# A change to a kernel

A Trainium2 kernel in Tile. Each change is traced through the code before it is run; then its result is given, and at the end why.

## The reference

~~~python
import math
import jax, jax.numpy as jnp
from jax import lax
import numpy as np
D_MODEL = 1024
BATCH = 1
SEQ = 512
DEPTH = 1
MIX_WIDTH = D_MODEL
POOL_WIDTH = MIX_WIDTH // 2
SGU_WIDTH = MIX_WIDTH - POOL_WIDTH
POOL_WINDOWS = (2, 4, 8, 16)
N_POOL_GROUPS = len(POOL_WINDOWS)
POOL_GROUP_DIM = POOL_WIDTH // N_POOL_GROUPS
SGU_HEADS = 4
SGU_HEAD_DIM = SGU_WIDTH // SGU_HEADS
SGU_CHUNK = 128
IN_WIDTH = POOL_WIDTH + 2 * SGU_WIDTH
PEER_HEADS = 8
PEER_N_KEYS = 128
PEER_N_EXPERTS = PEER_N_KEYS * PEER_N_KEYS
PEER_D_QUERY = 256
PEER_D_HALF = PEER_D_QUERY // 2
PEER_TOPK = 16
PEER_TOKEN_BLOCK = 128
NORM_EPS = 1e-6
kernel_name = "hybrid_pool_sgu_peer_block"
def _rmsnorm(x, g):
    xf = x.astype(jnp.float32)
    inv = lax.rsqrt(jnp.mean(xf * xf, axis=-1, keepdims=True) + NORM_EPS)
    return (xf * inv).astype(x.dtype) * g
def _layernorm(x, g, b):
    xf = x.astype(jnp.float32)
    mu = jnp.mean(xf, axis=-1, keepdims=True)
    var = jnp.mean(jnp.square(xf - mu), axis=-1, keepdims=True)
    return ((xf - mu) * lax.rsqrt(var + NORM_EPS)).astype(x.dtype) * g + b
def _pool_mixer(p, w_pool, pool_scale):
    B, S, _ = p.shape
    pg = p.reshape(B, S, N_POOL_GROUPS, POOL_GROUP_DIM)
    cs = jnp.cumsum(pg.astype(jnp.float32), axis=1)
    t = jnp.arange(S)
    means = []
    for g, win in enumerate(POOL_WINDOWS):
        c = cs[:, :, g]
        lag = jnp.pad(c, ((0, 0), (win, 0), (0, 0)))[:, :S]
        cnt = jnp.minimum(t + 1, win).astype(jnp.float32)[None, :, None]
        means.append((c - lag) / cnt)
    mean = jnp.stack(means, axis=2)
    d = (mean - pg.astype(jnp.float32)).astype(p.dtype)
    out = jnp.einsum('bsgc,gcd->bsgd', d, w_pool) * pool_scale
    return out.reshape(B, S, POOL_WIDTH)
def _spatial_gating(u, v, ln_g, ln_b, w_s, b_s):
    B, S, _ = u.shape
    nc = S // SGU_CHUNK
    u = u.reshape(B, nc, SGU_CHUNK, SGU_HEADS, SGU_HEAD_DIM)
    v = v.reshape(B, nc, SGU_CHUNK, SGU_HEADS, SGU_HEAD_DIM)
    v = _layernorm(v, ln_g, ln_b)
    mask = jnp.tril(jnp.ones((SGU_CHUNK, SGU_CHUNK), dtype=bool))
    w = jnp.where(mask[None], w_s, jnp.zeros_like(w_s))
    mixed = jnp.einsum('hts,bnshc->bnthc', w, v) + b_s.T[None, None, :, :, None]
    return (u * mixed).reshape(B, S, SGU_WIDTH)
def _peer(h, w_q, keys, u_tab, v_tab):
    B, S, D = h.shape
    T = B * S
    xs = h.reshape(T // PEER_TOKEN_BLOCK, PEER_TOKEN_BLOCK, D)
    def block(xc):
        q = (xc @ w_q).reshape(PEER_TOKEN_BLOCK, PEER_HEADS, 2, PEER_D_HALF)
        s = jnp.einsum('chpd,pkd->chpk', q, keys)
        s1, i1 = lax.top_k(s[:, :, 0], PEER_TOPK)
        s2, i2 = lax.top_k(s[:, :, 1], PEER_TOPK)
        cand = (s1[..., :, None] + s2[..., None, :]).reshape(PEER_TOKEN_BLOCK, PEER_HEADS, PEER_TOPK * PEER_TOPK)
        cv, ci = lax.top_k(cand, PEER_TOPK)
        a = jnp.take_along_axis(i1, ci // PEER_TOPK, axis=-1)
        b = jnp.take_along_axis(i2, ci % PEER_TOPK, axis=-1)
        expert = (a * PEER_N_KEYS + b).reshape(PEER_TOKEN_BLOCK, PEER_HEADS * PEER_TOPK)
        gate = jax.nn.softmax(cv.astype(jnp.float32), axis=-1).astype(xc.dtype)
        gate = gate.reshape(PEER_TOKEN_BLOCK, PEER_HEADS * PEER_TOPK)
        u_sel = jnp.take(u_tab, expert, axis=0)
        v_sel = jnp.take(v_tab, expert, axis=0)
        act = jax.nn.gelu(jnp.einsum('cd,ckd->ck', xc, u_sel), approximate=False)
        return jnp.einsum('ck,ckd->cd', gate * act, v_sel)
    out = lax.map(block, xs)
    return out.reshape(B, S, D)
def setup_inputs(seed: int = 0) -> dict:
    key = jax.random.key(seed)
    ks = jax.random.split(key, 20)
    f32 = jnp.float32
    L = DEPTH
    def nrm(k, shape, scale):
        return jax.random.normal(k, shape, f32) * scale
    def gain(k, shape):
        return 1.0 + 0.02 * jax.random.normal(k, shape, f32)
    return {
        "x": jax.random.normal(ks[0], (BATCH, SEQ, D_MODEL), f32),
        "norm_mix": gain(ks[1], (L, D_MODEL)),
        "w_in": nrm(ks[2], (L, D_MODEL, IN_WIDTH), D_MODEL ** -0.5),
        "pool_w": nrm(ks[3], (L, N_POOL_GROUPS, POOL_GROUP_DIM, POOL_GROUP_DIM), POOL_GROUP_DIM ** -0.5),
        "pool_scale": gain(ks[4], (L, N_POOL_GROUPS, POOL_GROUP_DIM)),
        "sgu_ln_g": gain(ks[5], (L, SGU_HEADS, SGU_HEAD_DIM)),
        "sgu_ln_b": nrm(ks[6], (L, SGU_HEADS, SGU_HEAD_DIM), 0.02),
        "sgu_w": nrm(ks[7], (L, SGU_HEADS, SGU_CHUNK, SGU_CHUNK), SGU_CHUNK ** -0.5),
        "sgu_b": gain(ks[8], (L, SGU_HEADS, SGU_CHUNK)),
        "out_norm_pool": gain(ks[9], (L, POOL_WIDTH)),
        "out_norm_sgu": gain(ks[10], (L, SGU_WIDTH)),
        "w_out": nrm(ks[11], (L, MIX_WIDTH, D_MODEL), MIX_WIDTH ** -0.5),
        "norm_ffn": gain(ks[12], (L, D_MODEL)),
        "peer_wq": nrm(ks[13], (L, D_MODEL, PEER_HEADS * PEER_D_QUERY), D_MODEL ** -0.5),
        "peer_keys": nrm(ks[14], (L, 2, PEER_N_KEYS, PEER_D_HALF), PEER_D_HALF ** -0.5),
        "peer_u": nrm(ks[15], (L, PEER_N_EXPERTS, D_MODEL), D_MODEL ** -0.5),
        "peer_v": nrm(ks[16], (L, PEER_N_EXPERTS, D_MODEL), PEER_TOPK ** -0.5),
        "norm_final": gain(ks[17], (D_MODEL,)),
    }
def reference(x, norm_mix, w_in, pool_w, pool_scale, sgu_ln_g, sgu_ln_b, sgu_w, sgu_b,
              out_norm_pool, out_norm_sgu, w_out, norm_ffn, peer_wq, peer_keys, peer_u, peer_v,
              norm_final):
    for l in range(DEPTH):
        h = _rmsnorm(x, norm_mix[l])
        z = h @ w_in[l]
        p = z[..., :POOL_WIDTH]
        gz = jax.nn.gelu(z[..., POOL_WIDTH:], approximate=False)
        gu = gz[..., :SGU_WIDTH]
        gv = gz[..., SGU_WIDTH:]
        a_out = _pool_mixer(p, pool_w[l], pool_scale[l])
        b_out = _spatial_gating(gu, gv, sgu_ln_g[l], sgu_ln_b[l], sgu_w[l], sgu_b[l])
        mixed = jnp.concatenate([_rmsnorm(a_out, out_norm_pool[l]),
                                 _rmsnorm(b_out, out_norm_sgu[l])], axis=-1)
        x = x + mixed @ w_out[l]
        h2 = _rmsnorm(x, norm_ffn[l])
        x = x + _peer(h2, peer_wq[l], peer_keys[l], peer_u[l], peer_v[l])
    return _rmsnorm(x, norm_final)
_drawn_inputs = setup_inputs
def setup_inputs(seed=0):
    import zlib
    import numpy as np
    out = dict(_drawn_inputs(seed))
    spreads = {}
    factors = {'norm_mix': 2.708,
     'pool_scale': 13.423,
     'sgu_ln_g': 32.23,
     'sgu_ln_b': 31.297,
     'sgu_b': 24.341,
     'out_norm_pool': 13.339,
     'out_norm_sgu': 12.338,
     'norm_ffn': 14.993,
     'norm_final': 8.3}
    for name, (base, spread) in spreads.items():
        noise = np.random.default_rng([zlib.crc32(name.encode()), seed]).standard_normal(out[name].shape)
        drawn = base * np.exp(spread * noise) if base else spread * noise
        out[name] = __import__('jax').numpy.asarray(drawn.astype(out[name].dtype))
    for name, factor in factors.items():
        out[name] = (out[name] * factor).astype(out[name].dtype)
    return out
~~~

## The kernel

This version passes the check below. Parts that the changes do not touch are left out, as marked.

~~~python
from contextlib import ExitStack
import concourse.bass as bass
import concourse.tile as tile
from concourse import mybir
from concourse._compat import with_exitstack
F32 = mybir.dt.float32
F32R = mybir.dt.float32r
BF16 = mybir.dt.bfloat16
I32 = mybir.dt.int32
U32 = mybir.dt.uint32
AF = mybir.ActivationFunctionType
OP = mybir.AluOpType
AX = mybir.AxisListType
PSUM = bass.MemoryType.PSUM
DRAM = bass.MemoryType.DRAM
P = 128
SEQ = 512
D = 1024
NB = D // P
NT = SEQ // P
HEADS = 8
TOPK = 16
NKEYS = 128
EPS = 1e-6
NEG = -3.0e38
GROUPS = [(0, 1, 16), (1, 1, 8), (2, 1, 5), (3, 1, 4), (4, 1, 3), (5, 3, 2), (8, 8, 1)]
NCAND = sum(m * n for _, m, n in GROUPS)
# ... lines 28 to 39 stand in the diff
@with_exitstack
def hybrid_block(ctx, tc, A):
    nc = tc.nc
    V, S, G, T = nc.vector, nc.scalar, nc.gpsimd, nc.tensor
    ctx.enter_context(tc.manual_schedule())
    def bcast(ap, n):
        return bass.AP(tensor=ap.tensor, offset=ap.offset, ap=[[0, P], [1, n]])
    keep = ctx.enter_context(tc.tile_pool(name="keep", bufs=1))
    strm = ctx.enter_context(tc.tile_pool(name="strm", bufs=1))
    dram = ctx.enter_context(tc.tile_pool(name="dram", bufs=1, space=DRAM))
    def kt(shape, dt, name):
        return keep.tile(shape, dt, name=name)
    units = []
    for i in range(12):
# ... lines 54 to 61 stand in the diff
        if i and i % 2 == 0:
# ... lines 63 to 72 stand in the diff
        where[k, a] = len(units)
# ... lines 74 to 98 stand in the diff
    def mm(out, l, r, start, stop):
# ... lines 100 to 122 stand in the diff
    ident = kt([P, P], F32, "ident")
# ... lines 124 to 130 stand in the diff
        def et(shape, dt, name, **k):
# ... lines 132 to 140 stand in the diff
        for d in range(NB):
            xr = et([P, SEQ], F32, "xr", bufs=4)
            nc.sync.dma_start(xr, A["xT"][:, d])
            if d % 2 == 0:
                load_to(d // 2 + 1)
# ... lines 146 to 191 stand in the diff
                    c = slice(j * SEQ, (j + 1) * SEQ)
                    for t in range(NT):
                        s = slice(t * P, (t + 1) * P)
                        mm(pb[t], xhi[:, d, s], wh[:, c], d == 0, False)
                        mm(pb[t], xhi[:, d, s], wl[:, c], False, False)
                        mm(pb[t], xlo[:, d, s], wh[:, c], False, d == NB - 1)
            for t in range(NT):
                evac(t, pb[t])
        gv, pp, gu, dT = e1[:, 0], e1[:, 1], e2[:, 0], e2[:, 1]
        proj(W_IN, lambda t, b: S.activation(gv[:, t], b, AF.Gelu, scale=inv1[:, t:t + 1]))
# ... lines 202 to 211 stand in the diff
        rsqrt(rln, vln, 1.0, ep)
        for t in range(NT):
            for h in range(4):
                s = gv[:, t, h * P:(h + 1) * P]
                V.tensor_scalar(s, s, mv[:, t, h, 0:1], rln[:, t, h:h + 1], op0=OP.subtract,
# ... lines 217 to 275 stand in the diff
                c = slice(j * SEQ, (j + 1) * SEQ)
                for t in range(NT):
                    s = slice(t * P, (t + 1) * P)
                    mm(pb[t], mhi[:, d, s], wh[:, c], k + j == 0, False)
                    mm(pb[t], mhi[:, d, s], wl[:, c], False, False)
                    mm(pb[t], mlo[:, d, s], wh[:, c], False, 2 * k + j == NB - 1)
        for t in range(NT):
            V.tensor_add(x2[t][:, :SEQ], x2[t][:, :SEQ], pb[t])
        split_to(W_OUT + 8)
        wu = [(hi.pop(W_OUT + 4 + k), lo.pop(W_OUT + 4 + k)) for k in range(4)]
        ss2 = et([P, NT], F32, "ss2")
        iv2 = et([P, NT], F32, "iv2")
        hns = {}
        def h2_norm(t):
            S.activation(junk, x2[t], AF.Square, accum_out=ss2[:, t:t + 1])
            rsqrt(iv2[:, t:t + 1], ss2[:, t:t + 1], D, ep)
            hn = h2nat if t == 0 else et([P, D], F32, "hn", bufs=2)
            V.scalar_tensor_tensor(hn, x2[t], iv2[:, t:t + 1], nff, op0=OP.mult, op1=OP.mult)
            hns[t] = hn
        def h2_trans(t):
            hn = hns[t]
            for q in range(2):
                b = bank([P, 4, P])
                for j in range(4):
                    d = 4 * q + j
                    T.transpose(b[:, j], hn[:, d * P:(d + 1) * P], ident)
# ... lines 302 to 308 stand in the diff
                wh, wl = wu[k]
                for j in range(2):
                    d = order[2 * k + j]
                    c = slice(j * SEQ, (j + 1) * SEQ)
# ... lines 313 to 351 stand in the diff
            return mp.tile(shape, dt, name=name, **k)
        iota2 = mt([P, P, 2], BF16, "iota2")
        G.iota(iota2, pattern=[[1, P], [0, 2]], base=0, channel_multiplier=0,
               allow_small_or_imprecise_dtypes=True)
        abT = mt([P, 2, TB, P], BF16, "abT")
        gT = mt([P, 3, TB, P], BF16, "gT")
        with tc.tile_pool(name="qp", bufs=1, side="right") as qp:
            def qt(shape, dt, name, **k):
                return qp.tile(shape, dt, name=name, **k)
            ef = qt([P, NT, HEADS, TOPK], F32, "ef")
            cv = qt([P, NT, HEADS, TOPK], F32, "cv")
            keysT = qt([P, 2, P], F32, "keysT")
            G.dma_start(keysT, A["keysT"])
            iock = qt([P, NCAND, TOPK], BF16, "iock")
            G.iota(iock, pattern=[[1, NCAND], [0, TOPK]], base=0, channel_multiplier=0,
                   allow_small_or_imprecise_dtypes=True)
            qTs = {}
            def q_unit(i):
                wh, wl = use(where["q", i])
                b = bank([P, SEQ])
                for d in range(NB):
                    e = slice(d * P, (d + 1) * P)
# ... lines 374 to 376 left out
                qTs[i] = qt([P, SEQ], F32, "qT", bufs=2, tag="qT")
                S.activation(qTs[i], b, AF.Copy)
            def top16(jobs):
                for v, ix, x, y in jobs:
                    V.max(v[:, 0:8], x)
                for v, ix, x, y in jobs:
                    V.max_index(ix[:, 0:8], v[:, 0:8], x)
                for v, ix, x, y in jobs:
                    V.match_replace(y, v[:, 0:8], x, NEG)
                for v, ix, x, y in jobs:
                    V.max(v[:, 8:16], y)
                for v, ix, x, y in jobs:
                    V.max_index(ix[:, 8:16], v[:, 8:16], y)
            val, idx = {}, {}
            def score_unit(i):
                h, p = divmod(i, 2)
                b = bank([P, NT, P])
                q = qTs.pop(i)
                for t in range(NT):
                    mm(b[:, t], q[:, t * P:(t + 1) * P], keysT[:, p], True, True)
                sc = qt([P, NT, P], F32, "sc", bufs=2, tag="sc")
                S.activation(sc, b, AF.Copy)
# ... lines 399 to 406 stand in the diff
                for i0, m, n in GROUPS:
                    sh = [P, NT, m, n]
                    ov = out[:, :, o:o + m * n].rearrange("p t (m n) -> p t m n", n=n)
                    eng.tensor_tensor(ov, a[:, :, i0:i0 + m, None].to_broadcast(sh),
                                      b[:, :, None, 0:n].to_broadcast(sh), op=OP.add)
                    o += m * n
# ... lines 413 to 426 stand in the diff
                eqs = []
                for t in range(0, NT, 2):
                    eq = qt(sh, BF16, "eq", bufs=2)
                    V.tensor_tensor(eq, iock[:, None].to_broadcast(sh),
# ... lines 431 to 436 stand in the diff
                        G.tensor_tensor(ml, eq, ce[:, t:t + 2, :, None].to_broadcast(sh), op=OP.mult)
                        sums.append((ef[:, t:t + 2, h], ml))
                pool_part.append(on_pool)
            pool_part, sums = [], []
            def flush():
                while sums:
# ... lines 443 to 467 stand in the diff
            V.tensor_reduce(sm, cv, AX.X, OP.add)
            V.reciprocal(rc, sm)
            gate = qt([P, NT, P], F32, "gate", bufs=2, tag="qT")
            V.tensor_mul(gate.rearrange("p t (h k) -> p t h k", k=TOPK), cv,
                         rc[:, :, :, None].to_broadcast([P, NT, HEADS, TOPK]))
            e2 = ef.rearrange("p t h k -> p t (h k)")
            ei = qt([P, NT, P], I32, "ei", bufs=2, tag="sc")
            V.tensor_copy(ei, e2)
            V.tensor_copy(eA, ei[:, 0])
            V.tensor_copy(gA, gate[:, 0])
            ai = qt([P, 2, NT, P], I32, "ai", bufs=2, tag="ml")
            V.tensor_scalar(ai[:, 0], ei, 7, None, op0=OP.arith_shift_right)
            V.tensor_scalar(ai[:, 1], ei, NKEYS - 1, None, op0=OP.bitwise_and)
            af = qt([P, 2, NT, P], F32, "af", bufs=2, tag="ml")
            V.tensor_copy(af, ai)
            gr = qt([P, TB, P], F32, "gr", bufs=2, tag="qT")
            for k in range(3):
                b = bank([P, TB, P])
                for t in range(TB):
                    T.transpose(b[:, t], gate[:, t + 1] if k == 2 else af[:, k, t + 1], ident)
                S.activation(gr if k == 2 else abT[:, k], b, AF.Copy)
            V.tensor_copy(gT[:, 0], gr)
            V.tensor_sub(gr, gr, gT[:, 0])
            V.tensor_copy(gT[:, 1], gr)
            V.tensor_sub(gT[:, 2], gr, gT[:, 1])
        sp = ctx2.enter_context(tc.tile_pool(name="sp", bufs=1, side="right"))
        sh = [P, UG // 2, P, 2]
# ... lines 495 to 501 stand in the diff
                ob = sp.tile(sh, BF16, name="ob", bufs=2)
# ... lines 503 to 527 stand in the diff
            nc.sync.dma_start(gts[g], gd[:, :, g * 128:(g + 1) * 128].rearrange("g b x -> b g x"))
        chi, clo = {}, {}
        def c_prep(a):
            if a >= NKEYS:
                return
            g, r = divmod(a, 4)
            if r == 0:
                if g + 1 < NKEYS // 4:
                    g_load(g + 1)
            c = lt([P, NBT], F32, "c", bufs=2)
            V.tensor_mul(c.rearrange("p (g t) -> p g t", t=32),
                         gl.pop(a).rearrange("p (g t) -> p g t", t=32),
                         gts[g][:, :, r * 32:(r + 1) * 32])
            chi[a] = lt([P, NBT], F32R, "chi", bufs=2)
            clo[a] = lt([P, NBT], F32R, "clo", bufs=2)
            S.activation(chi[a], c, AF.Copy)
            V.tensor_sub(clo[a], c, chi[a].bitcast(F32))
        acc = [[bank([P, SEQ]) for _ in range(2)] for _ in range(TB)]
        def v_block(a):
            vh, vl = use(where["v", a])
            ch, cl = chi.pop(a), clo.pop(a)
            f, l = a == 0, a == NKEYS - 1
            for t in range(TB):
                s = slice(t * P, (t + 1) * P)
                for k, (w, r) in enumerate(((ch, vh), (ch, vl), (cl, vh))):
# ... lines 553 to 558 stand in the diff
        NG = 5
        ga = {}
        gpos = [0]
        def gather(k):
            ga[k] = lt([P, D], F32, "ga", bufs=NG)
            tab, col = ("peer_u", k) if k < P else ("peer_v", k - P)
            G.indirect_dma_start(out=ga[k], out_offset=None, in_=A[tab],
                                 in_offset=bass.IndirectOffsetOnAxis(ap=eA[:, col:col + 1], axis=0))
        def a_step():
            k = gpos[0]
            if k >= 2 * P:
                return
            if k == 0:
                for j in range(NG - 1):
                    gather(j)
            gpos[0] += 1
            if k + NG - 1 < 2 * P:
                gather(k + NG - 1)
            g = ga.pop(k)
            if k < P:
                V.scalar_tensor_tensor(scr, g, 1.0, h2nat, op0=OP.mult, op1=OP.mult,
                                       accum_out=actA[:, k:k + 1])
                if k == P - 1:
# ... lines 582 to 604 stand in the diff
        u_block()
# ... lines 606 to 627 stand in the diff
    x = i["x"][0]
    a = {}
    a["x"] = c(x)
# ... lines 631 to 637 stand in the diff
    a["keysT"] = c(i["peer_keys"][0].transpose(2, 0, 1))
    a["sgu_wT"] = c(i["sgu_w"][0].transpose(2, 0, 1))
    a["sgu_bT"] = c(i["sgu_b"][0].T)
    a["pool_wT"] = c(i["pool_w"][0].transpose(1, 0, 2))
    for n in ("sgu_ln_g", "sgu_ln_b", "pool_scale", "out_norm_pool", "out_norm_sgu", "norm_ffn",
              "norm_final"):
        a[n] = c(i[n].reshape(-1))
    u = i["peer_u"][0]
    a["peer_u"] = c(u)
    a["peer_v"] = c(i["peer_v"][0])
    a["uT"] = c(u.reshape(NKEYS, P, NB, P).transpose(0, 3, 2, 1).reshape(NKEYS, P, D))
    a["c_ident"] = np.eye(P, dtype=np.float32)
    a["c_tril"] = np.triu(np.ones((P, P), np.float32))
# ... lines 651 to 653 left out
    for g, w in enumerate((2, 4, 8, 16)):
# ... lines 655 to 676 left out
~~~

## The check

Each version is built for the chip and then run in the instruction-level simulator with its race detector on. The run must end, and the outputs must be finite and agree with the reference within bounds. A version can fail by a data race, a semaphore race, a deadlock, NaN or inf, wrong values, a read of memory that it has not written, or a refusal by the build. The simulator fills memory that was never written with NaN and refuses most reads of bytes that still belong to an earlier tile. Tile gives a tile its slot at its first write; tiles of one tag take their slots in the order in which the code first writes them, while other ready work may be reordered; a deadlock over slots is found when the kernel is built.

## Change 1, to the kernel above

~~~diff
--- before.py
+++ after.py
@@ -28,12 +28,17 @@
 TB = NT - 1
 NBT = TB * P
 NTG = NBT // 32
-NGL = 41
+NGL = 50
 NLAST = 5
-UTAIL = 8
-RAW = 4
+UT1 = 4
+UT2 = 3
+UT3 = 5
+UHEAD = 2
+ATAIL = 0.48
+AEND = 4
+RAW = 3
 HL = 4
-AHEAD = 2
+AHEAD = 3
 UG = 8
 UQ = 1
 GFILL = 1.7
@@ -54,8 +59,8 @@
         units.append(A["w_in"][i])
     for i in range(8):
         units.append(A["w_out"][i])
-    seq, where = [], {}
-    nu = 0
+    seq, where = [("u", k) for k in range(UHEAD)], {}
+    nu = UHEAD
     for i in range(17):
         if i < 16:
             seq.append(("q", i))
@@ -63,10 +68,11 @@
             seq += [("u", nu + k) for k in range(UQ)]
             nu += UQ
     seq += [("u", a) for a in range(nu, NGL)]
-    n_early = len(seq)
+    n_early, nu = len(seq), NGL
     for a in range(NKEYS):
-        if a + NGL < NKEYS:
-            seq.append(("u", a + NGL))
+        if nu < NKEYS:
+            seq.append(("u", nu))
+            nu += 1
         seq.append(("v", a))
     W_IN, W_OUT, W_Q = 0, 12, 20
     for k, a in seq:
@@ -74,25 +80,35 @@
         units.append(A["w_q"][a] if k == "q" else A["uT"][a] if k == "u"
                      else A["peer_v"][a * P:(a + 1) * P])
     raw, hi, lo = {}, {}, {}
-    pos = {"load": 0, "split": 0}
-    lo_on_pool = lambda i: W_Q <= i < W_Q + n_early
+    halves = [slice(0, SEQ), slice(SEQ, D)]
+    after = {}
+    pos = {"load": 0, "split": 0, "ahead": 1}
+    lo_on_pool = lambda i: 1 <= i < W_Q + n_early or i >= len(units) - NGL - 2
     def load_to(n):
         while pos["load"] < min(n, len(units)):
             i = pos["load"]
             raw[i] = strm.tile([P, D], F32, name="raw", bufs=RAW)
-            nc.sync.dma_start(raw[i], units[i])
+            if i:
+                nc.sync.dma_start(raw[i], units[i])
+            else:
+                for c in halves:
+                    nc.sync.dma_start(raw[i][:, c], units[i][:, c])
             pos["load"] += 1
+            for dst, src in after.pop(i, ()):
+                nc.sync.dma_start(dst, src)
     def split_to(n):
         while pos["split"] < min(n, len(units)):
             i = pos["split"]
             load_to(i + 1)
             hi[i] = strm.tile([P, D], F32R, name="hi", bufs=HL)
             lo[i] = strm.tile([P, D], F32R, name="lo", bufs=HL)
-            S.activation(hi[i], raw[i], AF.Copy)
             eng = G if lo_on_pool(i) else V
-            eng.tensor_tensor(lo[i], raw[i], hi[i].bitcast(F32), op=OP.subtract)
+            for c in [slice(0, D)] if i else halves:
+                S.activation(hi[i][:, c], raw[i][:, c], AF.Copy)
+                eng.tensor_tensor(lo[i][:, c], raw[i][:, c], hi[i][:, c].bitcast(F32),
+                                  op=OP.subtract)
             pos["split"] += 1
-            load_to(i + RAW)
+            load_to(i + pos["ahead"])
     def use(i):
         split_to(i + 1 + AHEAD)
         return hi.pop(i), lo.pop(i)
@@ -100,23 +116,27 @@
         T.matmul(out, l, r, start=start, stop=stop)
     def rsqrt(y, ss, n, pool):
         sh = list(ss.shape)
+        one = len(sh) == 2 and sh[1] == 1
         m = pool.tile(sh, F32, name="rs_m", bufs=2)
+        r = pool.tile(sh, F32, name="rs_r", bufs=2)
         t = pool.tile(sh, F32, name="rs_t", bufs=2)
         yi = pool.tile(sh, I32, name="rs_y", bufs=2)
+        z = yi.bitcast(F32)
+        def residue():
+            if one:
+                V.scalar_tensor_tensor(r, z, m, z, op0=OP.mult, op1=OP.mult)
+            else:
+                V.tensor_mul(r, z, z)
+                V.tensor_mul(r, r, m)
         V.tensor_scalar(m, ss, 1.0 / n, EPS, op0=OP.mult, op1=OP.add)
-        V.tensor_scalar(yi, m.bitcast(I32), 1, None, op0=OP.arith_shift_right)
-        V.tensor_scalar(yi, yi, -1.0, float(0x5f3759df), op0=OP.mult, op1=OP.add)
-        z = yi.bitcast(F32)
-        one = len(sh) == 2 and sh[1] == 1
-        for k in range(3):
-            if one:
-                V.scalar_tensor_tensor(t, z, m, z, op0=OP.mult, op1=OP.mult)
-            else:
-                V.tensor_mul(t, z, z)
-                V.tensor_mul(t, t, m)
-            V.tensor_scalar(t, t, -0.5, 1.5, op0=OP.mult, op1=OP.add)
-            V.tensor_mul(y if k == 2 else z, z, t)
-    x2a = kt([P, D], F32, "x2a")
+        V.tensor_scalar(yi, m.bitcast(I32), -0.5, float(0x5f3759df), op0=OP.mult, op1=OP.add)
+        residue()
+        V.tensor_scalar(t, r, -0.5, 1.5, op0=OP.mult, op1=OP.add)
+        V.tensor_mul(z, z, t)
+        residue()
+        V.tensor_scalar(t, r, 0.375, -1.25, op0=OP.mult, op1=OP.add)
+        V.tensor_mul(t, t, r)
+        V.scalar_tensor_tensor(y, t, 1.875, z, op0=OP.add, op1=OP.mult)
     e1 = kt([P, 2, NT, SEQ], F32, "h2hi")
     e2 = kt([P, 2, NT, SEQ], F32, "h2lo")
     h2nat = kt([P, D], F32, "h2nat")
@@ -124,7 +144,8 @@
     eA = kt([P, P], I32, "eA")
     gA = kt([P, P], F32, "gA")
     fin = kt([P, 16], F32, "fin")
-    xd = dram.tile([TB, P, D], F32, name="xd")
+    gl0 = ctx.enter_context(tc.tile_pool(name="gl0p", bufs=1))
+    xd = dram.tile([NT, P, D], F32, name="xd")
     gd = dram.tile([NTG, P, NKEYS * 32], F32, name="gd")
     with tc.tile_pool(name="early", bufs=1, side="right") as ep, \
             tc.tile_pool(name="ps0", bufs=1, space=PSUM) as ps0:
@@ -132,9 +153,31 @@
             return ep.tile(shape, dt, name=name, **k)
         def bank(shape):
             return ps0.tile(shape, F32, name="bank", bufs=8)
-        x2b = et([P, TB, D], F32, "x2b")
-        x2 = [x2a] + [x2b[:, t] for t in range(TB)]
+        x2b = et([P, NT, D], F32, "x2b")
+        x2 = [x2b[:, t] for t in range(NT)]
         nmT = et([P, NB], F32, "nmT")
+        lng = et([P, SEQ], F32, "lng")
+        lnb = et([P, SEQ], F32, "lnb")
+        psc = et([P, SEQ], F32, "psc")
+        gpl = et([P, SEQ], F32, "gpl")
+        gsg = et([P, SEQ], F32, "gsg")
+        nff = et([P, D], F32, "nff")
+        swT = et([P, 4, P], F32, "swT")
+        sbT = et([P, 4], F32, "sbT")
+        pw = et([P, 4, P], F32, "pw")
+        cm = et([P, 4, 3, P], F32, "cm")
+        tril = et([P, P], F32, "tril")
+        after[4] = [(lng, bcast(A["sgu_ln_g"], SEQ)), (lnb, bcast(A["sgu_ln_b"], SEQ)),
+                    (swT, A["sgu_wT"]), (tril, A["c_tril"]), (sbT, A["sgu_bT"])]
+        after[6] = [(gsg, bcast(A["out_norm_sgu"], SEQ)), (ident, A["c_ident"])]
+        after[8] = [(cm, A["c_pool"]), (pw, A["pool_wT"])]
+        after[10] = [(psc, bcast(A["pool_scale"], SEQ)), (gpl, bcast(A["out_norm_pool"], SEQ))]
+        after[12] = [(nff, bcast(A["norm_ffn"], D))]
+        ss1 = et([P, NT], F32, "ss1")
+        inv1 = et([P, NT], F32, "inv1")
+        junk = et([P, D], F32, "junk")
+        V.memset(ss1, 0.0)
+        S.activation(inv1, ss1, AF.Gelu)
         nc.sync.dma_start(nmT, A["norm_mixT"])
         xhi = et([P, NB, SEQ], F32R, "xhi")
         xlo = et([P, NB, SEQ], F32R, "xlo")
@@ -146,46 +189,19 @@
             S.activation(xhi[:, d], xr, AF.Copy, scale=nmT[:, d:d + 1])
             V.scalar_tensor_tensor(xlo[:, d], xr, nmT[:, d:d + 1], xhi[:, d].bitcast(F32),
                                    op0=OP.mult, op1=OP.subtract)
-            if d == 0:
-                split_to(1)
-            if d == 2:
-                split_to(2)
-        q2 = nc.gpsimd
+            if d % 2 == 0:
+                split_to(d // 2 + 1)
         for t in range(NT):
-            q2.dma_start(x2[t], A["x"][t * P:(t + 1) * P])
-        ss1 = et([P, NT], F32, "ss1")
-        inv1 = et([P, NT], F32, "inv1")
-        junk = et([P, D], F32, "junk")
+            nc.sync.dma_start(x2[t], A["x"][t * P:(t + 1) * P])
+        pos["ahead"] = RAW
         for t in range(NT):
-            V.scalar_tensor_tensor(junk, x2[t], 1.0, x2[t], op0=OP.mult, op1=OP.mult,
-                                   accum_out=ss1[:, t:t + 1])
+            S.activation(junk, x2[t], AF.Square, accum_out=ss1[:, t:t + 1])
         rsqrt(inv1, ss1, D, ep)
-        lng = et([P, SEQ], F32, "lng")
-        lnb = et([P, SEQ], F32, "lnb")
-        psc = et([P, SEQ], F32, "psc")
-        gpl = et([P, SEQ], F32, "gpl")
-        gsg = et([P, SEQ], F32, "gsg")
-        nff = et([P, D], F32, "nff")
-        swT = et([P, 4, P], F32, "swT")
-        sbT = et([P, 4], F32, "sbT")
-        pw = et([P, 4, P], F32, "pw")
-        cm = et([P, 4, 3, P], F32, "cm")
-        tril = et([P, P], F32, "tril")
-        q2.dma_start(lng, bcast(A["sgu_ln_g"], SEQ))
-        q2.dma_start(lnb, bcast(A["sgu_ln_b"], SEQ))
-        q2.dma_start(swT, A["sgu_wT"])
-        q2.dma_start(tril, A["c_tril"])
-        q2.dma_start(cm, A["c_pool"])
-        q2.dma_start(sbT, A["sgu_bT"])
-        q2.dma_start(pw, A["pool_wT"])
-        q2.dma_start(psc, bcast(A["pool_scale"], SEQ))
-        q2.dma_start(gpl, bcast(A["out_norm_pool"], SEQ))
-        q2.dma_start(gsg, bcast(A["out_norm_sgu"], SEQ))
-        q2.dma_start(ident, A["c_ident"])
-        q2.dma_start(nff, bcast(A["norm_ffn"], D))
-        def proj(base, evac):
+        def proj(base, evac, between=None):
             pb = [bank([P, SEQ]) for _ in range(NT)]
             for k in range(4):
+                if k == 2 and between:
+                    between()
                 wh, wl = use(base + k)
                 for j in range(2):
                     d = 2 * k + j
@@ -202,10 +218,11 @@
         V.tensor_mul(swT, swT, tril[:, None, :].to_broadcast([P, 4, P]))
         mv = et([P, NT, 4, 2], F32, "mv")
         for t in range(NT):
+            st = et([P, 4, 6], F32, "st", bufs=2)
             for h in range(4):
-                st = et([P, 6], F32, "st", bufs=4)
-                V.bn_stats(st, gv[:, t, h * P:(h + 1) * P])
-                V.bn_aggr(mv[:, t, h], st)
+                V.bn_stats(st[:, h], gv[:, t, h * P:(h + 1) * P])
+            for h in range(4):
+                V.bn_aggr(mv[:, t, h], st[:, h])
         rln = et([P, NT, 4], F32, "rln")
         vln = et([P, NT, 4], F32, "vln")
         V.tensor_copy(vln, mv[:, :, :, 1])
@@ -217,59 +234,64 @@
                                 op1=OP.mult)
             V.tensor_mul(gv[:, t], gv[:, t], lng)
             V.tensor_add(gv[:, t], gv[:, t], lnb)
-        proj(W_IN + 4, lambda t, b: S.activation(pp[:, t], b, AF.Copy, scale=inv1[:, t:t + 1]))
-        proj(W_IN + 8, lambda t, b: S.activation(gu[:, t], b, AF.Gelu, scale=inv1[:, t:t + 1]))
+        proj(W_IN + 4, lambda t, b: S.activation(gu[:, t], b, AF.Gelu, scale=inv1[:, t:t + 1]))
+        ssa = et([P, NT], F32, "ssa")
+        ssb = et([P, NT], F32, "ssb")
+        iva = et([P, NT], F32, "iva")
+        ivb = et([P, NT], F32, "ivb")
+        def gating():
+            for h in range(4):
+                b = bank([P, NT, P])
+                c = slice(h * P, (h + 1) * P)
+                mm(b, swT[:, h], gv[:, :, c], True, True)
+                V.scalar_tensor_tensor(gu[:, :, c], b, sbT[:, h:h + 1], gu[:, :, c], op0=OP.add,
+                                       op1=OP.mult)
+            for t in range(NT):
+                S.activation(junk[:, :SEQ], gu[:, t], AF.Square, accum_out=ssb[:, t:t + 1])
+            rsqrt(ivb, ssb, SEQ, ep)
+            for t in range(NT):
+                V.scalar_tensor_tensor(gu[:, t], gu[:, t], ivb[:, t:t + 1], gsg, op0=OP.mult,
+                                       op1=OP.mult)
+        proj(W_IN + 8, lambda t, b: S.activation(pp[:, t], b, AF.Copy, scale=inv1[:, t:t + 1]),
+             gating)
+        mhi = et([P, NB, SEQ], F32R, "xhi")
+        mlo = et([P, NB, SEQ], F32R, "xlo")
+        def mixed_T(src, d):
+            b = bank([P, NT, P])
+            for t in range(NT):
+                T.transpose(b[:, t], src[:, t, (d % 4) * P:(d % 4 + 1) * P], ident)
+            f = b.rearrange("p t c -> p (t c)")
+            S.activation(mhi[:, d], f, AF.Copy)
+            V.tensor_sub(mlo[:, d], f, mhi[:, d].bitcast(F32))
+        for d in range(4, 8):
+            mixed_T(gu, d)
         for g in range(4):
             b = bank([P, NT, P])
             c = slice(g * P, (g + 1) * P)
             for t in range(NT):
                 mm(b[:, t], pp[:, t, c], cm[:, g, 0 if t == 0 else 1], True, t == 0)
                 if t:
-                    mm(b[:, t], pp[:, t - 1, c], cm[:, g, 2], False, True)
+                    mm(b[:, t, :16], pp[:, t - 1, c], cm[:, g, 2, :16], False, True)
             S.activation(dT[:, g], b.rearrange("p t c -> p (t c)"), AF.Copy)
-        for h in range(4):
-            b = bank([P, NT, P])
-            c = slice(h * P, (h + 1) * P)
-            mm(b, swT[:, h], gv[:, :, c], True, True)
-            V.scalar_tensor_tensor(gu[:, :, c], b, sbT[:, h:h + 1], gu[:, :, c], op0=OP.add,
-                                   op1=OP.mult)
         ao = et([P, NT, SEQ], F32, "ao")
-        ssa = et([P, NT], F32, "ssa")
-        ssb = et([P, NT], F32, "ssb")
-        iva = et([P, NT], F32, "iva")
-        ivb = et([P, NT], F32, "ivb")
         for t in range(NT):
             b = bank([P, SEQ])
             for g in range(4):
                 mm(b[:, g * P:(g + 1) * P], dT[:, g, t * P:(t + 1) * P], pw[:, g], True, True)
             V.tensor_mul(ao[:, t], b, psc)
-        for t in range(NT):
-            S.activation(junk[:, :SEQ], gu[:, t], AF.Square, accum_out=ssb[:, t:t + 1])
-        for t in range(NT):
             S.activation(junk[:, :SEQ], ao[:, t], AF.Square, accum_out=ssa[:, t:t + 1])
-        rsqrt(ivb, ssb, SEQ, ep)
-        for t in range(NT):
-            V.scalar_tensor_tensor(gu[:, t], gu[:, t], ivb[:, t:t + 1], gsg, op0=OP.mult,
-                                   op1=OP.mult)
         rsqrt(iva, ssa, SEQ, ep)
         for t in range(NT):
             V.scalar_tensor_tensor(ao[:, t], ao[:, t], iva[:, t:t + 1], gpl, op0=OP.mult,
                                    op1=OP.mult)
-        mhi = et([P, NB, SEQ], F32R, "xhi")
-        mlo = et([P, NB, SEQ], F32R, "xlo")
         order = [4, 5, 6, 7, 0, 1, 2, 3]
-        for d in order:
-            src = ao if d < 4 else gu
-            b = bank([P, NT, P])
-            for t in range(NT):
-                T.transpose(b[:, t], src[:, t, (d % 4) * P:(d % 4 + 1) * P], ident)
-            f = b.rearrange("p t c -> p (t c)")
-            S.activation(mhi[:, d], f, AF.Copy)
-            V.tensor_sub(mlo[:, d], f, mhi[:, d].bitcast(F32))
         h2hi = kt([P, NB, SEQ], F32R, "h2hi")
         h2lo = kt([P, NB, SEQ], F32R, "h2lo")
         pb = [bank([P, SEQ]) for _ in range(NT)]
         for k in range(4):
+            if k == 2:
+                for d in range(4):
+                    mixed_T(ao, d)
             wh, wl = use(W_OUT + k)
             for j in range(2):
                 d = order[2 * k + j]
@@ -302,7 +324,36 @@
                 o = h2hi[:, 4 * q:4 * q + 4, t * P:(t + 1) * P]
                 S.activation(o, b, AF.Copy)
                 V.tensor_sub(h2lo[:, 4 * q:4 * q + 4, t * P:(t + 1) * P], b, o.bitcast(F32))
-        for t in range(NT):
+        gl = {}
+        ucount = [0]
+        def u_steps(pb=None, pool=None):
+            a = ucount[0]
+            ucount[0] += 1
+            uh, ul = use(where["u", a])
+            b = ps.tile([P, NBT], F32, name="act", bufs=2) if pb is None else pb
+            for d in range(NB):
+                e = slice(d * P, (d + 1) * P)
+                mm(b, uh[:, e], h2hi[:, d, P:], d == 0, False)
+                mm(b, uh[:, e], h2lo[:, d, P:], False, False)
+                mm(b, ul[:, e], h2hi[:, d, P:], False, d == NB - 1)
+                if d < NB - 1:
+                    yield 1
+            if pool is None:
+                gl[a] = glp.tile([P, NBT], F32, name="gl", bufs=NGL + 1 - UHEAD)
+            else:
+                gl[a] = pool.tile([P, NBT], F32, name="gl0", bufs=UHEAD)
+            S.activation(gl[a], b, AF.Gelu)
+        running = []
+        def u_finish():
+            while running:
+                for _ in running.pop():
+                    pass
+        def u_block(pb=None, pool=None):
+            u_finish()
+            if ucount[0] < NKEYS:
+                for _ in u_steps(pb, pool):
+                    pass
+        for i, t in enumerate([1, 2, 3, 0]):
             b = bank([P, SEQ])
             s = slice(t * P, (t + 1) * P)
             for k in range(4):
@@ -313,39 +364,33 @@
                     mm(b, mhi[:, d, s], wh[:, c], k + j == 0, False)
                     mm(b, mhi[:, d, s], wl[:, c], False, False)
                     mm(b, mlo[:, d, s], wh[:, c], False, 2 * k + j == NB - 1)
+            if i > 1:
+                h2_trans(i - 1)
+            if t == 0:
+                h2_trans(3)
+                split_to(W_Q + 1)
             V.tensor_add(x2[t][:, SEQ:], x2[t][:, SEQ:], b)
-            if t:
-                G.dma_start(xd[t - 1], x2[t])
+            G.dma_start(xd[t], x2[t])
             h2_norm(t)
-            if t:
-                h2_trans(t - 1)
-        h2_trans(NT - 1)
+        for k in range(UHEAD):
+            u_block(bank([P, NBT]), gl0)
+            if k == 0:
+                h2_trans(0)
     ps = ctx.enter_context(tc.tile_pool(name="ps", bufs=1, space=PSUM))
     glp = ctx.enter_context(tc.tile_pool(name="glp", bufs=1))
     def bank(shape):
         return ps.tile(shape, F32, name="mmb", bufs=6)
-    gl = {}
-    ucount = [0]
-    def u_block():
-        a = ucount[0]
-        if a >= NKEYS:
-            return
-        ucount[0] += 1
-        uh, ul = use(where["u", a])
-        b = ps.tile([P, NBT], F32, name="act", bufs=2)
-        for d in range(NB):
-            e = slice(d * P, (d + 1) * P)
-            mm(b, uh[:, e], h2hi[:, d, P:], d == 0, False)
-            mm(b, uh[:, e], h2lo[:, d, P:], False, False)
-            mm(b, ul[:, e], h2hi[:, d, P:], False, d == NB - 1)
-        gl[a] = glp.tile([P, NBT], F32, name="gl", bufs=NGL + 1)
-        S.activation(gl[a], b, AF.Gelu)
     credit = [0.0]
     def fill(us):
         credit[0] += us
-        while credit[0] >= 3.84 and ucount[0] < NGL - NLAST:
-            credit[0] -= 3.84
-            u_block()
+        while credit[0] >= 0.48:
+            if not running:
+                if ucount[0] >= NGL - NLAST:
+                    return
+                running.append(u_steps())
+            credit[0] -= 0.48
+            if next(running[0], 0) == 0:
+                running.pop()
     with ExitStack() as ctx2:
         mp = ctx2.enter_context(tc.tile_pool(name="mid", bufs=1, side="right"))
         def mt(shape, dt, name, **k):
@@ -399,8 +444,7 @@
                 if p == 0:
                     val[h] = qt([P, NT, 2, TOPK], F32, "val", bufs=2)
                     idx[h] = qt([P, NT, 2, TOPK], U32, "idx", bufs=2)
-                s2 = qt([P, NT, P], F32, "s2")
-                top16([(val[h][:, t, p], idx[h][:, t, p], sc[:, t], s2[:, t])
+                top16([(val[h][:, t, p], idx[h][:, t, p], sc[:, t], sc[:, t])
                        for t in range(NT)])
             def pairs(eng, out, a, b):
                 o = 0
@@ -413,14 +457,12 @@
             def cand(h):
                 v = val.pop(h)
                 xf = qt([P, NT, 2, TOPK], F32, "xf", bufs=2)
-                V.tensor_copy(xf, idx.pop(h))
-                V.tensor_scalar(xf[:, :, 0], xf[:, :, 0], float(NKEYS), None, op0=OP.mult)
+                ix = idx.pop(h)
                 cs = qt([P, NT, NCAND], F32, "cs", bufs=2)
                 ce = qt([P, NT, NCAND], F32, "ce", bufs=2)
                 pairs(V, cs, v[:, :, 0], v[:, :, 1])
                 ci = qt([P, NT, TOPK], U32, "ci", bufs=2)
-                c2 = qt([P, NT, NCAND], F32, "c2")
-                top16([(cv[:, t, h], ci[:, t], cs[:, t], c2[:, t]) for t in range(NT)])
+                top16([(cv[:, t, h], ci[:, t], cs[:, t], cs[:, t]) for t in range(NT)])
                 cf = qt([P, NT, TOPK], BF16, "cf", bufs=2)
                 V.tensor_copy(cf, ci)
                 sh = [P, 2, NCAND, TOPK]
@@ -431,6 +473,8 @@
                                     cf[:, t:t + 2, None, :].to_broadcast(sh), op=OP.is_equal)
                     eqs.append((t, eq))
                 def on_pool():
+                    S.activation(xf[:, :, 0], ix[:, :, 0], AF.Copy, scale=float(NKEYS))
+                    S.activation(xf[:, :, 1], ix[:, :, 1], AF.Copy)
                     pairs(G, ce, xf[:, :, 0], xf[:, :, 1])
                     for t, eq in eqs:
                         ml = qt(sh, F32, "ml", bufs=2, tag="ml")
@@ -443,25 +487,30 @@
                     o, ml = sums.pop(0)
                     V.tensor_reduce(o, ml.rearrange("p t c k -> p t k c"), AX.X, OP.add)
             for i in range(17):
+                if i == 1:
+                    score_unit(0)
                 if i < 16:
                     q_unit(i)
                 if pool_part:
                     pool_part.pop(0)()
                 if i:
-                    score_unit(i - 1)
+                    if i > 1:
+                        score_unit(i - 1)
                     flush()
                     if i % 2 == 0:
                         cand((i - 1) // 2)
                         for _ in range(UQ):
                             u_block()
+            for _ in range(UT1):
+                u_block()
             pool_part.pop(0)()
+            for _ in range(UT2):
+                u_block()
             flush()
-            for _ in range(UTAIL // 2):
-                u_block()
             dl = qt([P, NT, HEADS, TOPK], F32, "dl", bufs=2, tag="sc")
             V.tensor_sub(dl, cv, cv[:, :, :, 0:1].to_broadcast([P, NT, HEADS, TOPK]))
             S.activation(cv, dl, AF.Exp)
-            for _ in range(UTAIL - UTAIL // 2):
+            for _ in range(UT3):
                 u_block()
             sm = qt([P, NT, HEADS], F32, "sm")
             rc = qt([P, NT, HEADS], F32, "rc")
@@ -495,7 +544,7 @@
         def col(x, c):
             return x[:, c:c + UG].rearrange("p (q j) -> p q j", j=2)[:, :, None, :].to_broadcast(sh)
         def scatter(tg):
-            gs = sp.tile([P, NKEYS, 32], F32, name="gs", bufs=2)
+            gs = [sp.tile([P, NKEYS // 2, 32], F32, name="gs", bufs=3) for _ in range(2)]
             for q in range(0, 32, UG):
                 t, c = divmod(tg * 32 + q, P)
                 io = iota2[:, None].to_broadcast(sh)
@@ -503,25 +552,27 @@
                 oa = sp.tile(sh, BF16, name="oa")
                 V.tensor_tensor(ob, io, col(abT[:, 1, t], c), op=OP.is_equal)
                 V.tensor_tensor(oa, io, col(abT[:, 0, t], c), op=OP.is_equal)
-                og = sp.tile([P, 3] + sh[1:], BF16, name="og", bufs=2)
+                og = {}
                 for r in range(3):
-                    V.tensor_tensor(og[:, r], oa, col(gT[:, r, t], c), op=OP.mult)
+                    og[r] = sp.tile(sh, BF16, name="og", bufs=4)
+                    V.tensor_tensor(og[r], oa, col(gT[:, r, t], c), op=OP.mult)
                 for i in range(0, UG, 4):
                     b = bank([P, 4, P])
                     for j in range(i, i + 4):
                         for r in range(3):
-                            mm(b[:, j - i], ob[:, j // 2, :, j % 2], og[:, r, j // 2, :, j % 2],
+                            mm(b[:, j - i], ob[:, j // 2, :, j % 2], og[r][:, j // 2, :, j % 2],
                                r == 0, r == 2)
-                    S.activation(gs[:, :, q + i:q + i + 4].rearrange("p a t -> p t a"), b, AF.Copy)
+                    for k in range(2):
+                        S.activation(gs[k][:, :, q + i:q + i + 4].rearrange("p a t -> p t a"),
+                                     b[:, :, k * 64:(k + 1) * 64], AF.Copy)
                 fill(GFILL)
-            S.dma_start(gd[tg], gs.rearrange("p a t -> p (a t)"))
+            for k in range(2):
+                S.dma_start(gd[tg][:, k * 2048:(k + 1) * 2048], gs[k].rearrange("p a t -> p (a t)"))
         for tg in range(NTG):
             scatter(tg)
     with tc.tile_pool(name="late", bufs=1, side="right") as lp:
         def lt(shape, dt, name, **k):
             return lp.tile(shape, dt, name=name, **k)
-        nfin = lt([P, D], F32, "nfin")
-        G.dma_start(nfin, bcast(A["norm_final"], D))
         gts = {}
         def g_load(g):
             gts[g] = lt([P, NTG, 4 * 32], F32, "gt", bufs=2)
@@ -553,6 +604,7 @@
                     for n in range(2):
                         mm(acc[t][n], w[:, s], r[:, n * SEQ:(n + 1) * SEQ], f and k == 0,
                            l and k == 2)
+        xe = {}
         actA = lt([P, P], F32, "actA")
         cA = lt([P, P], F32, "cA")
         scr = lt([P, D], BF16, "scr")
@@ -582,23 +634,38 @@
                     S.activation(cA, actA, AF.Gelu)
                     V.tensor_mul(cA, cA, gA)
             else:
-                V.scalar_tensor_tensor(x2a, g, cA[:, k - P:k - P + 1], x2a, op0=OP.mult,
-                                       op1=OP.add)
-        xe = {0: x2a}
+                c = cA[:, k - P:k - P + 1]
+                if k == P:
+                    xe[0] = keep.tile([P, D], F32, name="h2nat")
+                    V.tensor_scalar(xe[0], g, c, None, op0=OP.mult)
+                else:
+                    V.scalar_tensor_tensor(xe[0], g, c, xe[0], op0=OP.mult, op1=OP.add)
         def x_load():
-            for t in range(1, NT):
-                xe[t] = strm.tile([P, D], F32, name="raw", bufs=RAW)
-                nc.sync.dma_start(xe[t], xd[t - 1])
-        def finish(t):
-            y = xe[t]
+            for t in range(NT):
+                xe["x", t] = lt([P, D], F32, "ga", bufs=NG)
+                nc.sync.dma_start(xe["x", t], xd[t])
+            xe["g"] = lt([P, D], F32, "ga", bufs=NG)
+            nc.sync.dma_start(xe["g"], bcast(A["norm_final"], D))
+        def sums(t):
+            y = xe["x", t]
             if t:
                 for n in range(2):
                     c = slice(n * SEQ, (n + 1) * SEQ)
                     V.tensor_add(y[:, c], y[:, c], acc[t - 1][n])
+            else:
+                V.tensor_add(y, y, xe[0])
             S.activation(scr, y, AF.Square, accum_out=fin[:, t:t + 1])
-            rsqrt(fin[:, 4 + t:5 + t], fin[:, t:t + 1], D, lp)
-            V.scalar_tensor_tensor(y, y, fin[:, 4 + t:5 + t], nfin, op0=OP.mult, op1=OP.mult)
-            nc.sync.dma_start(A["out"][t * P:(t + 1) * P], y)
+            if t < NT - 1:
+                G.tensor_tensor(y, y, xe["g"], op=OP.mult)
+        def finish():
+            rsqrt(fin[:, 4:8], fin[:, 0:4], D, lp)
+            for t in (1, 2, 3, 0):
+                y, s = xe["x", t], fin[:, 4 + t:5 + t]
+                if t < NT - 1:
+                    V.tensor_scalar(y, y, s, None, op0=OP.mult)
+                else:
+                    V.scalar_tensor_tensor(y, y, s, xe["g"], op0=OP.mult, op1=OP.mult)
+                nc.sync.dma_start(A["out"][t * P:(t + 1) * P], y)
         while ucount[0] < NGL - 3:
             u_block()
         g_load(0)
@@ -606,22 +673,22 @@
         u_block()
         c_prep(0)
         u_block()
-        arate = 2 * P / (NKEYS - 8)
         ac = 0.0
+        arate = 2 * P / (NKEYS - NGL + ATAIL * (NGL - AEND)) + 1e-6
         for a in range(NKEYS):
             c_prep(a + 1)
             u_block()
             v_block(a)
-            ac += arate * (1.25 if a < NKEYS - NGL else 0.6)
-            while ac >= 1:
+            ac += arate if a < NKEYS - NGL else arate * ATAIL
+            while ac >= 1 and gpos[0] < 2 * P:
                 ac -= 1
                 a_step()
-        while gpos[0] < 2 * P:
-            a_step()
-        x_load()
-        finish(0)
+                if gpos[0] == 2 * P:
+                    x_load()
+                    sums(0)
         for t in range(1, NT):
-            finish(t)
+            sums(t)
+        finish()
 def _layout(i):
     import numpy as np
     c = np.ascontiguousarray
@@ -631,7 +698,7 @@
     a["xT"] = c(x.T.reshape(NB, P, SEQ).transpose(1, 0, 2))
     a["norm_mixT"] = c(i["norm_mix"][0].reshape(NB, P).T)
     w = i["w_in"][0].reshape(4, 2, P, 3, SEQ)
-    a["w_in"] = c(w[:, :, :, [2, 0, 1]].transpose(3, 0, 2, 1, 4).reshape(12, P, D))
+    a["w_in"] = c(w[:, :, :, [2, 1, 0]].transpose(3, 0, 2, 1, 4).reshape(12, P, D))
     w = i["w_out"][0].reshape(4, 2, P, 2, SEQ)[[2, 3, 0, 1]]
     a["w_out"] = c(w.transpose(3, 0, 2, 1, 4).reshape(8, P, D))
     a["w_q"] = c(i["peer_wq"][0].reshape(NB, P, 16, P).transpose(2, 1, 0, 3).reshape(16, P, D))
~~~

### Trace

1. Hunks in order.
- Constants: `NGL` 41→50, `RAW` 4→3, `AHEAD` 2→3, new `UHEAD`, `ATAIL`, `AEND`.
- Stream: two u units lead, `after` hooks hang constant loads on `load_to`, unit 0 is split in halves, `lo_on_pool` widens.
- `rsqrt`: new steps and tile `rs_r`. `x2a` goes, pool `gl0p` comes, `xd` has NT rows.
- Early: constants move to sync, w_in order changes, gating goes inside the third `proj`, pool matmul cut to `:16`, transposes split, token blocks run 1,2,3,0.
- `u_steps` becomes a generator; `fill` steps it.
- Top-16 in place; index scaling goes to ScalarE.
- `gs` is two half tiles with 3 slots, `og` single tiles with 4.
- Late: `xe[0]` takes tag `h2nat`, `x_load` takes tag `ga`, `sums` is new and `finish` is rewritten. Layout `[2, 1, 0]`.

2. Stream slots. Does `use(i)` overfill `hi` with HL=4? It splits to i+3, so i..i+3 are held. `hi[i+3]` needs the slot of i-1, whose matmuls stand earlier in the code. Early: `split_to(d // 2 + 1)` fills units 0..3; `use(1)` splits 4 after the matmuls of unit 0. W_OUT: `split_to(W_OUT + 8)` splits unit 19 after unit 15 was read; `wu` then holds 16..19. `split_to(W_Q + 1)` at t==0 needs unit 16, and the t==0 matmuls, the last of the order, are already above it. Raw: `load_to(i + RAW)` after split i reaches i+2 and takes the slot of i-1. Closed.

3. Are the constants written before their reads? The `after` lists are set before the first `load_to`. `use(1)` loads units 4 to 6, so `lng`, `lnb`, `swT`, `tril`, `sbT`, `gsg` and `ident` are issued in the first `proj`. `use(3)` splits unit 6 and loads unit 8 (`cm`, `pw`). Units 10 and 12 come in the second and third `proj`. `psc`, `gpl`, `nff` are read after those. `ss1` is cleared before the dummy Gelu. Closed.

4. `rsqrt`. `yi` is magic minus half the integer bits; the ALU is fp32 and rounds a value near 1e9 to some 64 units, far below the initial error of about 3%. After one Newton step the error is about 1.7e-3. The last step is z(1.875 - 1.25r + 0.375r²), the third-order form, giving an error near 1e-8. The code builds `0.375r - 1.25`, times r, then `(t + 1.875) * z`. For `[P, 1]`, `m` is the per-partition scalar. Closed.

5. Projections. The layout puts w_in columns in order gv, gu, p; the calls use `gv`, then `gu`, then `pp`. Gating runs at k == 2 of the third, when `gv` and `gu` are complete. Banks: four `pb` open plus four rotating of eight. The same count holds for `mixed_T(ao, d)` at k == 2 of W_OUT. `mhi` reuses tag `xhi` after the last `proj`. k=0,1 read d=4..7, filled from `gu`; k=2,3 read 0..3. Closed.

6. Pool matmul `b[:, t, :16]`. The previous chunk reaches output t only when t + 128 - s < 16, so t ≤ 14; the omitted columns would be zero for the reference windows. The lines filling `c_pool` are left out. Columns 16 on get `start` but no `stop`; the Trainium skill's PSUM page says the last flag has no observable effect, and the preceding start matmul wrote those columns. Values close; an objection to an unclosed group cannot be read from the code.

7. Token order 1,2,3,0. i=2 runs `h2_trans(1)`, i=3 runs `h2_trans(2)` and then `h2_trans(3)`. `hn` has 2 slots: t=1, t=2, then t=3 is written after `h2_trans(1)` is in the code. `u_block` 0 reads `h2hi[:, d, P:]`, blocks 1..3, all written; `h2_trans(0)` writes the first 128 columns. `xd[t]` gets all four blocks after the second-half add. Closed.

8. u order and slots. Stream: u0, u1, q0, q1, q2, u2, …; the code does q_unit(2), then `u_block`. Blocks: 2 + 8 + 12 = 22, `fill` to 45, the while loop to 47, three more to 50. A half-run generator is finished by `u_finish` at the next `u_block`, before any other `use`. At a=0, `c_prep(1)` has popped gl 0 and 1 (both in `gl0`), and gl 2..50 need 49 slots: `NGL + 1 - UHEAD` = 49. At a=1 gl 2 is popped before u 51. Closed exactly.

9. Space is near 208 KiB, so bytes. keep 38464, strm 45056, gl0 3072, glp 49×1536 = 75264: 161856. Query phase: mid 4352, qp about 41408 (ml 12800, eq 6400, qT and sc 4096 each, `s2` and `c2` gone): about 207616 against about 212,800. Scatter: gs 24576, og 8192, ob 4096, oa 2048, mid 4352: 205120. Late: ga 20480, gt 12288, c/chi/clo 9216, scr 2048, small ones about 1300: about 207200. All fit.

10. Top-16 in place. Does `match_replace` spoil a needed value? The first `max_index` loop runs over all jobs before the replace loop, and the later two want the replaced copy. Nothing else reads `sc` or `cs`. `ix` is captured; `on_pool` for h runs at i=2h+3, while `idx` for h+2 is first written at i=2h+5. ScalarE converts uint32 and scales to at most 16256, exact. `score_unit(0)` at i==1 comes after `q_unit(0)` and is skipped later. Closed.

11. Scatter. `gs[k]` has 64×32 = 2048 elements per partition and goes to `gd[tg][:, k*2048:…]`; the PSUM source is `b[:, :, k*64:…]`, the same keys. Two tiles in three slots: the next group waits on DMAs already in the code. `og` with 4 slots waits on earlier matmuls. Closed.

12. Late loop. arate = 256/100.08 + 1e-6 = 2.55795. After 78 trips 199.52; then 1.22782 a trip, and 46 trips reach 256 at a=123, the 1e-6 covering rounding. All gathers thus run inside the loop, and `x_load` and `sums(0)` fire. `xe[0]` takes the `h2nat` slot at k == P, after the last h2nat read at k == P-1. Five `ga` tiles in `x_load` wait on VectorE reads that precede them; no gather remains. Step 255 depends on no later load: no cycle.

13. Finish. Block 0 is x + `xe[0]`; blocks 1..3 add `acc` after the last `v_block`. GpSimd multiplies t=0..2 by the gain in SBUF, after the Square reads y; t=3 takes the gain in `finish`. `fin[:, 0:4]` is full before `rsqrt`. The name `sums` rebinds a list whose users have run. Closed.

14. No fault was found. The riskiest new accesses are `gl` at exactly 49 slots, closed by `gl0` holding the first two, and `xe[0]` on tag `h2nat`, closed by `if k == P`. What remains is the open columns of step 6 and unseen SBUF overhead. The forecast is a pass.

Verdict before the run: it passes the check (chance of passing: 82 in 100).

### Result

The version passed the check.

## Why change 1 passed

A near version gave wrong values:

~~~text
output 0 (1, 512, 1024): relative error 1.327e+00 (under 2e-2 is asked for); farthest at (0, 198, 808): -26.8786563873291 for 27.034730911254883
~~~

From that version to this one:

~~~diff
--- before.py
+++ after.py
@@ -699,5 +699,5 @@
     a["norm_mixT"] = c(i["norm_mix"][0].reshape(NB, P).T)
     w = i["w_in"][0].reshape(4, 2, P, 3, SEQ)
-    a["w_in"] = c(w[:, :, :, [2, 0, 1]].transpose(3, 0, 2, 1, 4).reshape(12, P, D))
+    a["w_in"] = c(w[:, :, :, [2, 1, 0]].transpose(3, 0, 2, 1, 4).reshape(12, P, D))
     w = i["w_out"][0].reshape(4, 2, P, 2, SEQ)[[2, 3, 0, 1]]
     a["w_out"] = c(w.transpose(3, 0, 2, 1, 4).reshape(8, P, D))
~~~

The place where this change could most easily have broken is the projection order. The old kernel called `proj(W_IN + 4, …)` for `pp` and `proj(W_IN + 8, …)` for `gu`. The new code puts `gu` second and `pp` last, so that `gating` can run inside the third projection. The tensor that feeds `units` must follow. `a["w_in"] = c(w[:, :, :, [2, 1, 0]]…)` does so: the reference splits the columns as pool, gu, gv, so 2, 1, 0 means gv, gu, pool, which matches the three calls.

The near version differs only in that line. Its `[2, 0, 1]` sends the pool columns through the Gelu into `gu`, and the gu columns, with no Gelu, into `pp`. Both blocks have the same shape, and every access is written and ordered as before. The message is therefore finite wrong values: relative error 1.327e+00, with -26.88 for 27.03 at one element.

The rule comes from the code: unit `base + k` must hold the column block that its call evacuates. `gating` is safe at `k == 2` because the earlier two calls completed `gv` and `gu`.

On a chip. No chip run of this version is shown, and a pass in the simulator leaves that open.

The trace in hindsight. The forecast was right. Step 5 decided it: it matched the layout to the three calls. Two steps contain a false detail. Step 3 says units 10 and 12 come "in the second and third `proj`". In fact `use(5)` splits unit 8 and loads up to 10, and `use(7)` splits unit 10 and loads up to 12, so both fall in the second. Step 8 says "`fill` to 45". With 48 calls of 1.7, 81.6 in all, about 170 steps of 0.48 run at 8 a block, so `ucount` reaches 44; the while loop still brings it to 47, and the 49 slots hold.

Step 6 rested on the left-out `c_pool` lines and left the open `stop` columns undecided; the pass settles both for the simulator and builder. The pass also settles the unseen SBUF overhead of step 14.

To carry over. When a change reorders calls that consume blocks of a host-packed weight, check the packing permutation against the new call order: blocks of equal shape swap without any error but wrong values.
